# Reordering of the MLA front end, finer final chunk of the first output/PLE block, and a merged last window with late splits in the stick-breaking layer

A Trainium2 kernel in Tile, reviewed for correctness before it was run.

## The reference

~~~python
import math
import jax, jax.numpy as jnp
from jax import lax
import numpy as np
D_MODEL = 1024
BATCH = 1
SEQ = 512
DEPTH = 2
N_A = DEPTH // 2
N_B = DEPTH - N_A
PLE_DIM = 256
N_HEADS = 16
HEAD_DIM = 64
ROPE_DIM = 32
QK_DIM = HEAD_DIM + ROPE_DIM
Q_LORA = 384
KV_LORA = 256
MIX_WIDTH = N_HEADS * HEAD_DIM
MLA_IN = Q_LORA + KV_LORA + ROPE_DIM + MIX_WIDTH
SB_IN = 2 * MIX_WIDTH
ROPE_THETA = 10000.0
Q_BLOCK = 128
EPS = 1e-6
kernel_name = "yoco_mla_stickbreaking_hybrid"
def rmsnorm(x, g):
    xf = x.astype(jnp.float32)
    y = xf * lax.rsqrt(jnp.mean(xf * xf, axis=-1, keepdims=True) + EPS)
    return (y * g.astype(jnp.float32)).astype(x.dtype)
def rope(x, pos):
    half = ROPE_DIM // 2
    inv = 1.0 / (ROPE_THETA ** (jnp.arange(half, dtype=jnp.float32) / half))
    ang = pos.astype(jnp.float32)[..., None] * inv
    cos = jnp.cos(ang)[:, :, None, :]
    sin = jnp.sin(ang)[:, :, None, :]
    x1 = x[..., :half].astype(jnp.float32)
    x2 = x[..., half:].astype(jnp.float32)
    out = jnp.concatenate([x1 * cos - x2 * sin, x2 * cos + x1 * sin], axis=-1)
    return out.astype(x.dtype)
def _blocks(q):
    B, H, S, d = q.shape
    nb = S // Q_BLOCK
    return q.reshape(B, H, nb, Q_BLOCK, d).transpose(2, 0, 1, 3, 4), nb
def _unblocks(o):
    nb, B, H, qb, d = o.shape
    return o.transpose(1, 2, 0, 3, 4).reshape(B, H, nb * qb, d)
def causal_softmax_attention(q, k, v):
    S = q.shape[2]
    qb, nb = _blocks(q)
    s_idx = jnp.arange(S)
    scale = QK_DIM ** -0.5
    def one(args):
        qi, bi = args
        t_idx = bi * Q_BLOCK + jnp.arange(Q_BLOCK)
        logits = jnp.einsum('bhqd,bhkd->bhqk', qi, k,
                            preferred_element_type=jnp.float32) * scale
        mask = s_idx[None, :] <= t_idx[:, None]
        w = jax.nn.softmax(jnp.where(mask, logits, -jnp.inf), axis=-1)
        return jnp.einsum('bhqk,bhkd->bhqd', w.astype(v.dtype), v)
    return _unblocks(lax.map(one, (qb, jnp.arange(nb))))
def stick_breaking_attention(q, k, v):
    S = q.shape[2]
    qb, nb = _blocks(q)
    s_idx = jnp.arange(S)
    scale = HEAD_DIM ** -0.5
    def one(args):
        qi, bi = args
        t_idx = bi * Q_BLOCK + jnp.arange(Q_BLOCK)
        z = jnp.einsum('bhqd,bhkd->bhqk', qi, k,
                       preferred_element_type=jnp.float32) * scale
        mask = s_idx[None, :] < t_idx[:, None]
        log_beta = jax.nn.log_sigmoid(z)
        log_one_minus = jnp.where(mask, jax.nn.log_sigmoid(-z), 0.0)
        tail = lax.cumsum(log_one_minus, axis=log_one_minus.ndim - 1,
                          reverse=True) - log_one_minus
        a = jnp.where(mask, jnp.exp(log_beta + tail), 0.0)
        return jnp.einsum('bhqk,bhkd->bhqd', a.astype(v.dtype), v)
    return _unblocks(lax.map(one, (qb, jnp.arange(nb))))
def mla_layer(x, positions, ln_g, w_in, q_norm_g, kv_norm_g, w_q_up, w_kv_up,
              q_head_g, k_head_g, w_out):
    B, S, _ = x.shape
    h = rmsnorm(x, ln_g)
    proj = h @ w_in
    c_q, c_kv, k_rope, gate = jnp.split(
        proj, [Q_LORA, Q_LORA + KV_LORA, Q_LORA + KV_LORA + ROPE_DIM], axis=-1)
    q = (rmsnorm(c_q, q_norm_g) @ w_q_up).reshape(B, S, N_HEADS, QK_DIM)
    kv = (rmsnorm(c_kv, kv_norm_g) @ w_kv_up).reshape(B, S, N_HEADS, 2 * HEAD_DIM)
    k_nope, v = kv[..., :HEAD_DIM], kv[..., HEAD_DIM:]
    k = jnp.concatenate(
        [k_nope, jnp.broadcast_to(k_rope[:, :, None, :], (B, S, N_HEADS, ROPE_DIM))], axis=-1)
    q = rmsnorm(q, q_head_g)
    k = rmsnorm(k, k_head_g)
    q = jnp.concatenate([q[..., :HEAD_DIM], rope(q[..., HEAD_DIM:], positions)], axis=-1)
    k = jnp.concatenate([k[..., :HEAD_DIM], rope(k[..., HEAD_DIM:], positions)], axis=-1)
    o = causal_softmax_attention(q.transpose(0, 2, 1, 3), k.transpose(0, 2, 1, 3),
                                 v.transpose(0, 2, 1, 3))
    o = o.transpose(0, 2, 1, 3).reshape(B, S, MIX_WIDTH) * jax.nn.silu(gate)
    return x + o @ w_out
def sb_layer(x, k_sh, v_sh, ln_g, w_in, w_out):
    B, S, _ = x.shape
    h = rmsnorm(x, ln_g)
    q, gate = jnp.split(h @ w_in, [MIX_WIDTH], axis=-1)
    q = q.reshape(B, S, N_HEADS, HEAD_DIM).transpose(0, 2, 1, 3)
    o = stick_breaking_attention(q, k_sh, v_sh)
    o = o.transpose(0, 2, 1, 3).reshape(B, S, MIX_WIDTH) * jax.nn.silu(gate)
    return x + o @ w_out
def setup_inputs(seed: int = 0) -> dict:
    key = jax.random.key(seed)
    ks = jax.random.split(key, 24)
    def w(k, shape, fan_in):
        return jax.random.normal(k, shape, jnp.float32) * (fan_in ** -0.5)
    def gain(k, shape):
        return 1.0 + 0.02 * jax.random.normal(k, shape, jnp.float32)
    x = jax.random.normal(ks[0], (BATCH, SEQ, D_MODEL), jnp.float32)
    p = jax.random.normal(ks[1], (DEPTH, BATCH, SEQ, PLE_DIM), jnp.float32)
    offs = jax.random.randint(ks[2], (BATCH, 1), 0, 1024, dtype=jnp.int32)
    positions = offs + jnp.arange(SEQ, dtype=jnp.int32)[None, :]
    return {
        "x": x,
        "p": p,
        "positions": positions,
        "mla_ln_g": gain(ks[3], (N_A, D_MODEL)),
        "mla_w_in": w(ks[4], (N_A, D_MODEL, MLA_IN), D_MODEL),
        "mla_q_norm_g": gain(ks[5], (N_A, Q_LORA)),
        "mla_kv_norm_g": gain(ks[6], (N_A, KV_LORA)),
        "mla_w_q_up": w(ks[7], (N_A, Q_LORA, N_HEADS * QK_DIM), Q_LORA),
        "mla_w_kv_up": w(ks[8], (N_A, KV_LORA, N_HEADS * 2 * HEAD_DIM), KV_LORA),
        "mla_q_head_g": gain(ks[9], (N_A, QK_DIM)),
        "mla_k_head_g": gain(ks[10], (N_A, QK_DIM)),
        "mla_w_out": w(ks[11], (N_A, MIX_WIDTH, D_MODEL), MIX_WIDTH),
        "kv_ln_g": gain(ks[12], (D_MODEL,)),
        "w_kv_shared": w(ks[13], (D_MODEL, 2 * MIX_WIDTH), D_MODEL),
        "sb_ln_g": gain(ks[14], (N_B, D_MODEL)),
        "sb_w_in": w(ks[15], (N_B, D_MODEL, SB_IN), D_MODEL),
        "sb_w_out": w(ks[16], (N_B, MIX_WIDTH, D_MODEL), MIX_WIDTH),
        "ple_w_proj": w(ks[17], (DEPTH, PLE_DIM, D_MODEL), PLE_DIM),
        "ple_w_gate": w(ks[18], (DEPTH, D_MODEL, D_MODEL), D_MODEL),
    }
def reference(x, p, positions, mla_ln_g, mla_w_in, mla_q_norm_g, mla_kv_norm_g,
              mla_w_q_up, mla_w_kv_up, mla_q_head_g, mla_k_head_g, mla_w_out,
              kv_ln_g, w_kv_shared, sb_ln_g, sb_w_in, sb_w_out,
              ple_w_proj, ple_w_gate):
    B, S, _ = x.shape
    k_sh = v_sh = None
    for i in range(DEPTH):
        if i < N_A:
            x = mla_layer(x, positions, mla_ln_g[i], mla_w_in[i], mla_q_norm_g[i],
                          mla_kv_norm_g[i], mla_w_q_up[i], mla_w_kv_up[i],
                          mla_q_head_g[i], mla_k_head_g[i], mla_w_out[i])
        else:
            j = i - N_A
            x = sb_layer(x, k_sh, v_sh, sb_ln_g[j], sb_w_in[j], sb_w_out[j])
        x = x + jax.nn.sigmoid(x @ ple_w_gate[i]) * (p[i] @ ple_w_proj[i])
        if i == N_A - 1:
            kv = rmsnorm(x, kv_ln_g) @ w_kv_shared
            k_sh = kv[..., :MIX_WIDTH].reshape(B, S, N_HEADS, HEAD_DIM).transpose(0, 2, 1, 3)
            v_sh = kv[..., MIX_WIDTH:].reshape(B, S, N_HEADS, HEAD_DIM).transpose(0, 2, 1, 3)
    return x
_drawn_inputs = setup_inputs
def setup_inputs(seed=0):
    import zlib
    import numpy as np
    out = dict(_drawn_inputs(seed))
    spreads = {}
    factors = {'mla_ln_g': 8.0,
     'mla_q_norm_g': 8.0,
     'mla_kv_norm_g': 8.0,
     'mla_q_head_g': 8.0,
     'mla_k_head_g': 8.0,
     'kv_ln_g': 8.0,
     'sb_ln_g': 8.0}
    for name, (base, spread) in spreads.items():
        noise = np.random.default_rng([zlib.crc32(name.encode()), seed]).standard_normal(out[name].shape)
        drawn = base * np.exp(spread * noise) if base else spread * noise
        out[name] = __import__('jax').numpy.asarray(drawn.astype(out[name].dtype))
    for name, factor in factors.items():
        out[name] = (out[name] * factor).astype(out[name].dtype)
    return out
~~~

## The kernel before

This version passed the check below.

Parts that the change does not touch are left out, as marked.

~~~python
from contextlib import contextmanager
import concourse.bass as bass
from concourse import mybir
from concourse.masks import make_identity
F32 = mybir.dt.float32
F32R = mybir.dt.float32r
BF16 = mybir.dt.bfloat16
I32 = mybir.dt.int32
AF = mybir.ActivationFunctionType
ALU = mybir.AluOpType
AX = mybir.AxisListType
PSUM = bass.MemoryType.PSUM
DRAM = bass.MemoryType.DRAM
P = 128
S = 512
D = 1024
NK = D // P
NT = S // P
NH = 16
HD = 64
RD = 32
QK = HD + RD
QL = 384
KL = 256
GH = 4
NG = NH // GH
EPS = 1e-6
NEG = -1.0e30
NCOL = 29
C_LN, C_QN, C_KVN, C_KVLN, C_SBLN = 0, 8, 11, 13, 21
INV_FREQ = [1.0, 0.5623413324356079, 0.3162277638912201, 0.17782793939113617, 0.10000000149011612,
# ... lines 32 to 34 left out
PTC = 11 * P
WARM = 10
MLA_LEAD = (4, 4, 2)
MLA_PRIO = (50, 50, 50, 50)
MLA_FILL = (0, 100)
SB_PREP = 60
SPREAD = "gst"
SPREAD_PLE = "gsttt"
def _two_pi_parts():
# ... lines 44 to 46 left out
    for _ in range(2):
        e = math.floor(math.log2(abs(rest)))
        q = 2.0 ** (e - 11)
        c = round(rest / q) * q
        parts.append(c)
        rest -= c
    parts.append(rest)
    return parts
def f32(ap):
    return ap.bitcast(F32)
def trunk_kernel(tc, A):
    from contextlib import ExitStack
    with ExitStack() as ctx:
        Trunk(ctx, tc, A).run()
class Trunk:
    def __init__(self, ctx, tc, A):
        self.tc, self.nc, self.A = tc, tc.nc, A
        self.cp = ctx.enter_context(tc.tile_pool(name="cp", bufs=1))
        self.sp = ctx.enter_context(tc.tile_pool(name="sp", bufs=1))
        self.pp = ctx.enter_context(tc.tile_pool(name="pp", bufs=1, space=PSUM))
        self.dp = ctx.enter_context(tc.tile_pool(name="dp", bufs=1, space=DRAM))
        self.n = 0
        self.lin = False
        self.last_pe = None
    BUFS = {"A": 8, "B": 10, "qk": 8, "hat": 6, "gate": 8, "v": 2, "f": 6, "e": 8, "ws": 3, "wh": 3, "wl": 3, "R": 1,
            "sm": 16, "smg": 3, "g": 2, "s": 2, "t": 4}
    def t(self, shape, dt, tag):
        self.n += 1
        return self.sp.tile(shape, dt, tag=tag, name=f"{tag}{self.n}", bufs=self.BUFS[tag])
    def ps(self, shape, tag):
        self.n += 1
        return self.pp.tile(shape, F32, tag=tag, name=f"{tag}{self.n}", bufs=self.BUFS[tag])
    @contextmanager
    def pri(self, d):
        self.tc.cur_priority += d
        yield
        self.tc.cur_priority -= d
    def gps(self, shape):
        tag = self.cyc[0]
        self.cyc = self.cyc[1:] + tag
        return self.ps(shape, tag)
    def const(self, shape, dt, name):
        return self.cp.tile(shape, dt, tag=name, name=name)
    def pe(self, ins):
        if self.lin:
            if self.last_pe is not None:
                self.tc.add_manual_dep(ins.ins, self.last_pe.name,
# ... lines 94 to 96 left out
        return ins
    def mm(self, *a, **kw):
        return self.pe(self.nc.tensor.matmul(*a, **kw))
    def tr(self, *a):
        return self.pe(self.nc.tensor.transpose(*a))
    def mm3(self, ps, wh, wl, xh, xl, first, last):
        mm = self.mm
        mm(ps, lhsT=wh, rhs=xh, start=first, stop=False)
        mm(ps, lhsT=wh, rhs=xl, start=False, stop=False)
        mm(ps, lhsT=wl, rhs=xh, start=False, stop=last)
    def split_w(self, src, shape, lo_engine=None):
        nc = self.nc
        lo_engine = lo_engine or self.lo_engine
        wh = self.t(shape, F32R, "wh")
        wl = self.t(shape, F32R, "wl")
        nc.scalar.copy(out=wh, in_=src)
        lo_engine.tensor_tensor(out=wl, in0=src, in1=f32(wh), op=ALU.subtract)
        return wh, wl
    def load_w(self, src, shape):
        ws = self.t(shape, F32, "ws")
        self.nc.sync.dma_start(out=ws, in_=src)
        return ws
    def split_act(self, src, tag, scale=None, lo_engine=None):
        nc = self.nc
        if tag == "A":
            pair = self.t([P, 2, S], F32R, tag)
            hi, lo = pair[:, 0], pair[:, 1]
        else:
# ... lines 125 to 131 left out
        return hi, lo
    def gemm(self, w_dram, acts, evac, first=None):
        for m in range(w_dram.shape[0]):
            self.gemm_chunk(w_dram[m], m, acts, evac, k0=first(m) if first else 0)
# ... lines 136 to 138 left out
    def gemm_gen(self, w_dram, m, acts, evac, gain=None, k0=0, k1=NK, parts=1):
# ... lines 140 to 149 left out
        for i in range(parts):
# ... lines 151 to 158 left out
            with self.pri(-self.wp):
                evac(m, ps, cs) if parts > 1 else evac(m, ps)
    def row_of(self, col):
        nc = self.nc
        ps = self.ps([P, S], "t")
# ... lines 164 to 168 left out
    def setup(self):
# ... lines 170 to 185 left out
        nc.gpsimd.affine_select(out=self.mask[:, S - P:S], in_=self.mask[:, S - P:S], pattern=[[-1, P]],
                                compare_op=ALU.is_ge, fill=NEG, base=0, channel_multiplier=1)
        nc.gpsimd.affine_select(out=self.maskb[:, S - P:S], in_=self.maskb[:, S - P:S], pattern=[[-1, P]],
                                compare_op=ALU.not_equal, fill=1.0, base=0, channel_multiplier=1)
        self.maskp = self.const([P, 3 * P], BF16, "maskp")
        nc.vector.memset(self.maskp, 0.0)
        for c in (1, 2):
            d = self.maskp[:, c * P:(c + 1) * P]
            nc.gpsimd.affine_select(out=d, in_=d, pattern=[[-1, P]], compare_op=ALU.not_equal, fill=1.0, base=0,
                                    channel_multiplier=1)
        self.pt = []
        for i in range(2):
            pair = []
            for nm in "hl":
                t = self.const([P, PTC], F32R, f"pt{nm}{i}")
                nc.vector.memset(f32(t[:, 9 * P:10 * P]), 0.0)
                pair.append(t)
            self.pt.append(pair)
    def load_small(self):
        nc, A = self.nc, self.A
        self.hg = self.const([QK, 2], F32, "hg")
        nc.sync.dma_start(out=self.hg, in_=A["head_cols"])
        self.grow = self.const([P, 2 * RD], F32, "grow")
        nc.sync.dma_start(out=self.grow, in_=A["rope_gains"].to_broadcast((P, 2 * RD)))
        self.pos = self.const([P, NT], I32, "pos")
        nc.sync.dma_start(out=self.pos, in_=A["positions"])
    def rope_tables(self):
        nc = self.nc
        v = nc.vector
        H = RD // 2
        shp = [P, NT, H]
        inv = self.const([P, H], F32, "inv")
        for i, f in enumerate(INV_FREQ):
            nc.gpsimd.memset(inv[:, i:i + 1], f)
        posf = self.const([P, NT], F32, "posf")
        v.tensor_copy(out=posf, in_=self.pos)
        r = self.const(shp, F32, "ang")
        v.tensor_tensor(out=r, in0=posf.unsqueeze(2).to_broadcast(shp), in1=inv.unsqueeze(1).to_broadcast(shp),
                        op=ALU.mult)
        magic = 1.5 * 2.0 ** 23
        k = self.const(shp, F32, "turn")
        kh = self.const(shp, F32, "turnh")
        v.tensor_scalar(out=k, in0=r, scalar1=0.15915494309189535, scalar2=magic, op0=ALU.mult, op1=ALU.add)
        v.tensor_scalar(out=k, in0=k, scalar1=-magic, scalar2=None, op0=ALU.add)
        v.tensor_scalar(out=kh, in0=k, scalar1=1.0 / 2048, scalar2=magic, op0=ALU.mult, op1=ALU.add)
        v.tensor_scalar(out=kh, in0=kh, scalar1=-magic, scalar2=2048.0, op0=ALU.add, op1=ALU.mult)
        v.tensor_tensor(out=k, in0=k, in1=kh, op=ALU.subtract)
        for c in _two_pi_parts():
            for q in (kh, k):
                v.scalar_tensor_tensor(out=r, in0=q, scalar=-c, in1=r, op0=ALU.mult, op1=ALU.add)
        lim = 3.1415925
        v.tensor_scalar(out=r, in0=r, scalar1=lim, scalar2=-lim, op0=ALU.min, op1=ALU.max)
        cos, sin = k, kh
        nc.scalar.activation(sin, r, AF.Sin)
        v.scalar_tensor_tensor(out=r, in0=r, scalar=-1.0, in1=r, op0=ALU.mult, op1=ALU.max)
        v.tensor_scalar(out=r, in0=r, scalar1=-1.0, scalar2=1.5707963267948966, op0=ALU.mult, op1=ALU.add)
        nc.scalar.activation(cos, r, AF.Sin)
        self.tabs = []
        for i in range(2):
            ct = self.const([P, NT, RD], F32, f"ct{i}")
            st = self.const([P, NT, RD], F32, f"st{i}")
            g1 = self.grow[:, i * RD:i * RD + H].unsqueeze(1).to_broadcast(shp)
            g2 = self.grow[:, i * RD + H:(i + 1) * RD].unsqueeze(1).to_broadcast(shp)
            v.tensor_tensor(out=ct[:, :, 0:H], in0=cos, in1=g1, op=ALU.mult)
            v.tensor_tensor(out=ct[:, :, H:RD], in0=cos, in1=g2, op=ALU.mult)
            v.scalar_tensor_tensor(out=st[:, :, 0:H], in0=sin, scalar=-1.0, in1=g2, op0=ALU.mult, op1=ALU.mult)
            v.tensor_tensor(out=st[:, :, H:RD], in0=sin, in1=g1, op=ALU.mult)
            self.tabs.append((ct, st))
    def rope(self, out, x, ct, st):
        nc = self.nc
        H = RD // 2
        t1 = self.t(list(x.shape), F32, "f")
        if len(x.shape) == 4:
            ct, st = [a.unsqueeze(2).to_broadcast(x.shape) for a in (ct, st)]
        lo, hi = [(slice(None),) * (len(x.shape) - 1) + (q,) for q in (slice(0, H), slice(H, RD))]
        nc.gpsimd.tensor_tensor(out=t1[lo], in0=x[hi], in1=st[lo], op=ALU.mult)
        nc.gpsimd.tensor_tensor(out=t1[hi], in0=x[lo], in1=st[hi], op=ALU.mult)
        nc.gpsimd.tensor_tensor(out=out, in0=x, in1=ct, op=ALU.mult)
        nc.gpsimd.tensor_tensor(out=out, in0=out, in1=t1, op=ALU.add)
    def mla_in(self):
        nc, A = self.nc, self.A
        gc = self.const([P, NCOL], F32, "gc")
        self.gc = gc
        MC = (QL + KL) // P
        tags = "ggssttt"
        acc = [self.ps([P, S], x) for x in tags[:MC]]
        xacts = []
        sqx = self.t([P, S], F32, "f")
        xss = []
        def square(k):
            if k == 0:
                nc.scalar.activation(sqx, xss[k], AF.Square)
            else:
                sq = self.t([P, S], F32, "f")
                nc.scalar.activation(sq, xss[k], AF.Square)
                nc.gpsimd.tensor_tensor(out=sqx, in0=sqx, in1=sq, op=ALU.add)
        for k in range(NK):
            xg = self.t([P, S + 8], F32, "e")[:, 0:S + 1]
            nc.sync.dma_start(out=xg, in_=A["xT"][k])
            xs, gx = xg[:, 0:S], xg[:, S:S + 1]
            cuts = (0, P, QL + KL) if k == 0 else (0, QL + KL)
            ws = self.t([P, QL + KL], F32, "ws")
            for a, b in zip(cuts, cuts[1:]):
                nc.sync.dma_start(out=ws[:, a:b], in_=A["w_c"][k][:, a:b])
            if k == 2:
                nc.sync.dma_start(out=gc, in_=A["gain_cols"])
            if k == 0:
                xh, xl = self.split_act(xs, "A", scale=gx)
            wh = self.t([P, QL + KL], F32R, "wh")
            wl = self.t([P, QL + KL], F32R, "wl")
            for a, b in zip(cuts, cuts[1:]):
                nc.scalar.copy(out=wh[:, a:b], in_=ws[:, a:b])
                (nc.vector if k < 2 else nc.gpsimd).tensor_tensor(out=wl[:, a:b], in0=ws[:, a:b], in1=f32(wh[:, a:b]),
                                                                  op=ALU.subtract)
            if k > 0:
                xh, xl = self.split_act(xs, "A", scale=gx)
            xacts.append((xh, xl))
            for m in range(MC):
                self.mm3(acc[m], wh[:, m * P:(m + 1) * P], wl[:, m * P:(m + 1) * P], xh, xl, k == 0, k == NK - 1)
            xss.append(xs)
            if k > 0:
                square(k - 1)
        square(NK - 1)
        self.xacts = xacts
        self.load_small()
        sqs = []
        lats = []
        for m in range(MC):
            lats.append(self.split_act(acc[m], "B", scale=gc[:, C_QN + m:C_QN + m + 1]))
            if m in (0, QL // P):
                sq = self.t([P, S], F32, "f")
                nc.scalar.activation(sq, acc[m], AF.Square)
                sqs.append(sq)
            else:
                s2 = self.t([P, S], F32, "f")
                nc.scalar.activation(s2, acc[m], AF.Square)
                nc.gpsimd.tensor_tensor(out=sqs[-1], in0=sqs[-1], in1=s2, op=ALU.add)
        self.cq, self.ckv = lats[:QL // P], lats[QL // P:]
        sps = self.ps([P, 3, NT], "t")
        for i, sq in enumerate([sqx] + sqs):
            for t in range(NT):
                nc.tensor.matmul(sps[:, i, t:t + 1], lhsT=sq[:, t * P:(t + 1) * P], rhs=self.ones[:, 0:1],
                                 start=True, stop=True)
        st = self.const([P, 3, NT], F32, "stats")
        v = nc.vector
        v.tensor_copy(out=st, in_=sps)
        w = self.const([P, 8, NT], F32, "statw")
        vx, vq, vkv, exx, euq, t0, skv2, krc = [w[:, i] for i in range(8)]
        v.tensor_scalar(out=vx, in0=st[:, 0], scalar1=1.0 / D, scalar2=EPS, op0=ALU.mult, op1=ALU.add)
        v.tensor_scalar(out=exx, in0=vx, scalar1=EPS, scalar2=None, op0=ALU.mult)
        v.scalar_tensor_tensor(out=vq, in0=st[:, 1], scalar=1.0 / QL, in1=exx, op0=ALU.mult, op1=ALU.add)
        v.scalar_tensor_tensor(out=vkv, in0=st[:, 2], scalar=1.0 / KL, in1=exx, op0=ALU.mult, op1=ALU.add)
        v.tensor_scalar(out=euq, in0=vq, scalar1=EPS, scalar2=None, op0=ALU.mult)
        self.euq = euq
        sx = self.const([P, 2, NT], F32, "sxkv")
        nc.gpsimd.tensor_tensor(out=sx[:, 0], in0=vx, in1=self.mhalf.to_broadcast((P, NT)), op=ALU.pow)
        nc.gpsimd.tensor_tensor(out=sx[:, 1], in0=vkv, in1=self.mhalf.to_broadcast((P, NT)), op=ALU.pow)
        self.sx, self.skv = sx[:, 0], sx[:, 1]
        v.scalar_tensor_tensor(out=skv2, in0=self.skv, scalar=1.0 / QK, in1=self.skv, op0=ALU.mult, op1=ALU.mult)
        self.skv2 = skv2
        self.R1 = self.row_of(self.sx)
        self.krw = (t0, krc)
        hs = self.const([QK, 1], F32, "hs")
        nc.vector.memset(hs, QK ** -0.5)
        nc.vector.scalar_tensor_tensor(out=hs[0:HD], in0=self.hg[0:HD, 0:1], scalar=QK ** -0.5,
                                       in1=self.hg[0:HD, 1:2], op0=ALU.mult, op1=ALU.mult)
        self.hs = hs
    def k_rope(self):
        nc, v = self.nc, self.nc.vector
        t0, krc = self.krw
        ws = self.load_w(self.A["w_r"], [P, NK, RD])
        wr = self.t([P, NK, 2 * RD], F32R, "wh")
        nc.scalar.copy(out=wr[:, :, 0:RD], in_=ws)
        v.tensor_tensor(out=wr[:, :, RD:2 * RD], in0=ws, in1=f32(wr[:, :, 0:RD]), op=ALU.subtract)
        kt = self.ps([2 * RD, S], "t")
        for k in range(NK):
            for i, x in enumerate(self.xacts[k]):
                nc.tensor.matmul(kt, lhsT=wr[:, k], rhs=x, start=(k == 0 and i == 0), stop=(k == NK - 1 and i == 1))
        krt = self.t([2 * RD, S], F32, "f")
        nc.scalar.copy(out=krt, in_=kt)
        kps = self.ps([P, NT, 2 * RD], "t")
        for t in range(NT):
            nc.tensor.transpose(kps[:, t], krt[:, t * P:(t + 1) * P], self.ident[0:2 * RD, 0:2 * RD])
        kr = self.const([P, NT, RD], F32, "kr")
        nc.scalar.copy(out=kr, in_=kps[:, :, RD:2 * RD])
        v.tensor_tensor(out=kr, in0=kps[:, :, 0:RD], in1=kr, op=ALU.add)
        ksq = self.t([P, NT, RD], F32, "f")
        v.tensor_tensor(out=ksq, in0=kr, in1=kr, op=ALU.mult)
        v.tensor_reduce(t0, ksq, axis=AX.X, op=ALU.add)
        v.tensor_tensor(out=krc, in0=self.sx, in1=self.sx, op=ALU.mult)
        v.scalar_tensor_tensor(out=krc, in0=krc, scalar=1.0 / QK, in1=t0, op0=ALU.mult, op1=ALU.mult)
        v.tensor_scalar(out=krc, in0=krc, scalar1=EPS, scalar2=None, op0=ALU.add)
        self.krc = krc
        self.rope_tables()
        self.krot = self.const([P, NT, RD], F32, "krot")
        self.rope(self.krot, kr, *self.tabs[1])
    def gate_raw(self, R, tag):
        def evac(m, ps):
            g = self.t([P, S], F32, tag)
            self.nc.vector.tensor_tensor(out=g, in0=ps, in1=R, op=ALU.mult)
            self.gates[m] = g
        return evac
    def silu(self, m):
        nc = self.nc
        sg = self.t([P, S], F32, "f")
        nc.scalar.activation(sg, self.gates[m], AF.Sigmoid)
        nc.gpsimd.tensor_tensor(out=self.gates[m], in0=self.gates[m], in1=sg, op=ALU.mult)
    def gated(self, m):
        o = self.outs[m]
        e = self.nc.gpsimd if m < NK - 1 else self.nc.vector
        e.tensor_tensor(out=o, in0=o, in1=self.gates[m], op=ALU.mult)
        self.og[m] = self.split_act(o, "A")
    def mla_group(self, g, res):
        nc, A, v = self.nc, self.A, self.nc.vector
        with self.pri(-self.wp):
            wq = self.load_w(A["w_q"][g], [P, 3, GH * QK])
            wqh, wql = self.split_w(wq, [P, 3, GH * QK])
        qn = [self.t([P, NT, 2, QK], F32, "hat") for _ in range(2)]
        sm = self.t([P, 8, NT * GH], F32, "smg")
        ssq, uq, rq, ssk, uk, rk, fa, fb = [sm[:, i] for i in range(8)]
        for t in range(NT):
            ts = slice(t * P, (t + 1) * P)
            ps = self.gps([P, GH * QK])
            for k in range(3):
                ch, cl = self.cq[k]
                with self.pri(self.mp):
                    self.mm3(ps, ch[:, ts], cl[:, ts], wqh[:, k], wql[:, k], k == 0, k == 2)
                if k < 2:
                    yield
            sq = self.t([P, GH, QK], F32, "f")
            nc.scalar.activation(sq, ps, AF.Square)
            for i in range(2):
                nc.scalar.copy(out=qn[i][:, t].rearrange("p h d -> p (h d)"), in_=ps[:, 2 * i * QK:2 * (i + 1) * QK])
            v.tensor_reduce(ssq[:, t * GH:(t + 1) * GH], sq, axis=AX.X, op=ALU.add)
            if t < NT - 1:
                yield
        b4 = lambda a: a.unsqueeze(2).to_broadcast((P, NT, GH))
        r4 = lambda a: a.rearrange("p (t h) -> p t h", t=NT)
        with self.pri(0):
            v.scalar_tensor_tensor(out=r4(uq), in0=r4(ssq), scalar=1.0 / QK, in1=b4(self.euq), op0=ALU.mult, op1=ALU.add)
            nc.gpsimd.tensor_tensor(out=rq, in0=uq, in1=self.mhalf.to_broadcast((P, NT * GH)), op=ALU.pow)
            v.tensor_scalar(out=uq, in0=rq, scalar1=-1.0, scalar2=None, op0=ALU.mult)
            for i, q in enumerate(qn):
                self.rope(q[:, :, :, HD:QK], q[:, :, :, HD:QK], *self.tabs[0])
        yield
# ... lines 431 to 434 left out
        V = self.t([P, NT, GH, 2 * HD], F32R, "v")
        for t in range(NT):
            ts = slice(t * P, (t + 1) * P)
            ps = self.gps([P, 2, GH, HD])
            for k in range(2):
# ... lines 440 to 442 left out
                if k == 0:
                    yield
            sq = self.t([P, GH, HD], F32, "f")
            nc.scalar.activation(sq, ps[:, 0], AF.Square)
            for i in range(2):
                nc.scalar.copy(out=kn[i][:, t, :, 0:HD], in_=ps[:, 0, 2 * i:2 * i + 2])
# ... lines 449 to 546 left out
    def sb_group(self, g, res):
# ... lines 548 to 566 left out
        V = self.t([P, NT, GH, 2 * HD], F32R, "v")
# ... lines 568 to 574 left out
        for t in range(NT):
            ts = slice(t * P, (t + 1) * P)
            ps = self.gps([P, GH, HD])
            for k in range(NK):
                xh, xl = self.x2[k]
                wh, wl = halves[k // 4]
                self.mm3(ps, xh[:, ts], xl[:, ts], wh[:, k % 4], wl[:, k % 4], k == 0, k == NK - 1)
                if k % 2 and k < NK - 1:
                    yield
            self.v_evac(V[:, t], ps, self.r2[:, t:t + 1])
            yield
    def sb_scores(self, u, qs, ks):
# ... lines 587 to 589 left out
        for j, c0, nb in parts:
            for i, (q, k) in enumerate(terms):
                for hh in range(2):
                    rows = slice(hh * HD, (hh + 1) * HD)
                    self.mm(ps[hh][:, c0 * P:(c0 + nb) * P], lhsT=q[rows, j * P:(j + 1) * P],
                            rhs=k[rows, 0:nb * P], start=i == 0, stop=i == 2, tile_position=(hh * HD, 0))
        return ps
    def sb_front(self, u, ps):
        nc, v = self.nc, self.nc.vector
        n = (3, 3, 4)[u] * P
        mask = self.maskp if u == 0 else self.maskb[:, S - n:S]
# ... lines 601 to 609 left out
            for j, a, z in spans:
                nc.scalar.activation(b[:, a:z], p[:, a:z], AF.Sigmoid, scale=self.qsc[:, 1, j:j + 1])
            if u == 0:
                v.memset(b[:, 2 * P - 1:2 * P], 0.0)
        for om, b in zip(oms, bs):
            x = om[:, 0:n][:, ::-1]
            v.tensor_tensor_scan(out=x, data0=x, data1=mask[:, ::-1], initial=0.0, op0=ALU.mult, op1=ALU.max)
            nc.gpsimd.tensor_tensor(out=b[:, 0:n], in0=b[:, 0:n], in1=om[:, 1:n + 1], op=ALU.mult)
        return bs
    def sb_layer(self, windows, pair):
        NU = 3
        GS = NU * GH // 2
        N = NU * NH // 2
        bs, ready = {}, None
        for i in range(N + 2):
            n, gen = windows[min(i // GS, len(windows) - 1)]
            turns = GS if i < N else 2
            step = i % GS if i < N else i - N
            quota = n * (step + 1) // turns - n * step // turns
            marks = [quota * x // 6 for x in range(7)]
            if i == N:
                self.cyc = "gs"
            def fill(a, z):
                for _ in range(marks[z] - marks[a]):
                    next(gen, None)
            if i < N:
                m, u = divmod(i, NU)
                qs, ks, V = self.groups[i // GS]
                bs[i] = self.sb_front(u, self.sb_scores(u, qs[m], ks[m]))
            fill(0, 1)
            if ready is not None:
                self.av(2 * ready, self.groups[ready // 2][2])
            fill(1, 3)
            b = i - 1
            if 0 <= b < N:
                e = bs.pop(b)
                self.pt_evac(2 * (b // NU), b % NU, e[0])
            fill(3, 4)
            if ready is not None:
                self.av(2 * ready + 1, self.groups[ready // 2][2])
                pair(ready)
                ready = None
            fill(4, 5)
            if 0 <= b < N:
                self.pt_evac(2 * (b // NU) + 1, b % NU, e[1])
                if b % NU == NU - 1:
                    ready = b // NU
            fill(5, 6)
            if i < N and i % GS == GS - 1 or i == N + 1:
                for _ in gen:
                    pass
    def pp_gemm(self, i, halves=(0, 1), early="B"):
        nc, A = self.nc, self.A
        pacts = []
        ps = self.load_w(A["pT"][i], [P, 2, S])
        for k in range(2):
            pacts.append(self.split_act(ps[:, k], "B"))
        if halves[0] == 0:
            self.ppt = [None] * NK
        for half in halves:
            if half:
                big = self.t([P, NK // 2, S], F32, "v")
            wh, wl = self.split_w(self.load_w(A["w_pp"][i, half], [P, 4, 2, P]), [P, 4, 2, P])
            for mc in range(4):
# ... lines 674 to 679 left out
                o = self.t([P, S], F32, early) if half == 0 else big[:, mc]
                nc.scalar.copy(out=o, in_=ps)
                self.ppt[half * 4 + mc] = o
                yield
    def out_half(self, m, w_out, resid, tag):
        nc = self.nc
        def evac(m, ps):
            xs = self.t([P, S], F32, "f")
            nc.sync.dma_start(out=xs, in_=resid[m])
            self.part[m] = self.t([P, S], F32, tag)
            nc.vector.tensor_tensor(out=self.part[m], in0=ps, in1=xs, op=ALU.add)
        yield from self.gemm_gen(w_out[m], m, self.og, evac, k0=0, k1=NK // 2)
    def out_ple(self, i, w_out, resid, w_gate, finish, last_parts):
        nc, A, v = self.nc, self.A, self.nc.vector
        x1 = [None] * NK
        big = self.t([P, NK // 2, S], F32, "v")
        full = [big[:, m] if m < NK // 2 else self.t([P, S + 8], F32, "e")[:, 0:S] for m in range(NK)]
        def evac(m, ps):
            src = self.part.get(m)
            if src is None:
                src = self.t([P, S], F32, "f")
                nc.sync.dma_start(out=src, in_=resid[m])
            v.tensor_tensor(out=full[m], in0=ps, in1=src, op=ALU.add)
            x1[m] = self.split_act(full[m], ("qk", "gate"))
        self.lo_engine = v
        self.gemm(w_out, self.og, evac, lambda m: NK // 2 if m in self.part else 0)
        def evac2(m, ps, cs=slice(0, S)):
            g = self.t([P, S], F32, "f")[:, cs]
            nc.scalar.activation(g, ps, AF.Sigmoid)
            e = v if m >= NK - 3 else nc.gpsimd
# ... lines 710 to 714 left out
    def layer(self, windows, prep, front, pair, prep_lead, lead, av_lag, off):
        hp = self.tc.high_priority
        heads, es = {}, {}
        NS = NH * NT
        GS = GH * NT
        done = [0] * NG
        for i in range(-prep_lead, NS + lead + av_lag):
            ip = i + prep_lead
            if ip < NS:
                g = ip // GS
                if ip % NT == 0:
                    with hp(offset=off[0]):
                        heads[ip // NT] = prep(ip // NT, *self.groups[g])
                n, gen = windows[g]
                while done[g] * GS < n * (ip % GS + 1):
                    next(gen, None)
                    done[g] += 1
                if ip % GS == GS - 1:
                    for _ in gen:
                        pass
            if 0 <= i < NS:
# ... lines 736 to 743 left out
            c = b - av_lag
            if 0 <= c < NS and c % NT == NT - 1:
                h = c // NT
                with hp(offset=off[3]):
                    self.av(h, heads[h][-1])
                if h % 2:
                    pair(h // 2)
    def chain(self, *parts):
        for p in parts:
            yield from p
            yield
    def run(self):
        nc, A, v = self.nc, self.A, self.nc.vector
        self.lo_engine = nc.vector
        self.cyc = "g"
        self.wp, self.mp = 0, 0
        self.sb_lo = nc.vector
        self.xres = [A["xT"][m][:, 0:S] for m in range(NK)]
        self.setup()
        self.mla_in()
        self.gates, self.outs, self.og = [[None] * NK for _ in range(3)]
        self.groups = [[] for _ in range(NG)]
        self.out_tag = "f"
        self.part = {}
        def half(m):
            return self.out_half(m, A["w_o"][0], self.xres, "gate" if m < NK // 2 else "hat")
        def gates(*ms, silu=()):
            for m in ms:
                yield from self.gemm_gen(A["w_g"][m], m, self.xacts, self.gate_raw(self.R1, "gate"))
                yield
            for m in silu:
                self.silu(m)
        grp = lambda g: self.mla_group(g, self.groups[g])
        self.k_rope()
        self.cyc = SPREAD
        for _ in grp(0):
            pass
        for m in range(4):
            for _ in gates(m, silu=(m,)):
                pass
        embed = self.pp_gemm(0)
        def some(n):
            for _ in range(n):
                next(embed, None)
                yield
        windows = [(30, self.chain(grp(1), gates(4))),
                   (30, self.chain(grp(2), gates(5))),
                   (49, self.chain(grp(3), gates(6, 7, silu=range(4, 8)), half(0), half(1))),
                   (44, self.chain(some(5), *[half(m) for m in range(2, NK)], some(10)))]
        self.cyc = "g"
        self.wp, self.mp = MLA_FILL
        self.lo_engine = nc.gpsimd
        self.layer(windows, self.mla_prep, self.mla_front, self.gated, *MLA_LEAD, MLA_PRIO)
        self.cyc = SPREAD_PLE
        self.wp, self.mp = 0, 0
        for _ in embed:
            pass
        x2d = self.dp.tile([NK, P, S], F32, tag="x2d", name="x2d")
        self.x2 = [None] * NK
        sqs = []
        def fin0(m, x, cs):
            nc.sync.dma_start(out=x2d[m], in_=x)
            self.x2[m] = self.split_act(x, "A")
            if m == 0:
                sqs.append(self.t([P, S], F32, "f"))
                nc.scalar.activation(sqs[0], x, AF.Square)
            else:
                sq = self.t([P, S], F32, "f")
                nc.scalar.activation(sq, x, AF.Square)
                if m < NK - 2:
                    nc.gpsimd.tensor_tensor(out=sqs[0], in0=sqs[0], in1=sq, op=ALU.add)
                else:
                    sqs.append(sq)
        self.out_ple(0, A["w_o"][0], self.xres, A["w_pg"][0], fin0, 1)
        self.lin = True
        for _ in self.pp_gemm(1, (0,), "hat"):
            pass
        self.R2 = None
        self.r2 = r2 = self.const([P, NT], F32, "r2")
        self.late = []
        self.groups = [[] for _ in range(NG)]
        grp = lambda g: self.sb_group(g, self.groups[g])
        self.cyc = SPREAD_PLE
        first = grp(0)
        for _ in range(NK):
            next(first)
        sps = self.ps([P, NT], "t")
        for t in range(NT):
            for i, sq in enumerate(sqs):
                self.mm(sps[:, t:t + 1], lhsT=sq[:, t * P:(t + 1) * P], rhs=self.ones[:, 0:1], start=i == 0,
                        stop=i == len(sqs) - 1)
        v.tensor_scalar(out=r2, in0=sps, scalar1=1.0 / D, scalar2=EPS, op0=ALU.mult, op1=ALU.add)
        nc.gpsimd.tensor_tensor(out=r2, in0=r2, in1=self.mhalf.to_broadcast((P, NT)), op=ALU.pow)
        for _ in range(NK):
            next(first)
        self.R2 = self.row_of(r2)
        for f in self.late:
            f()
        self.qsc = self.const([P, 2, NT], F32, "qsc")
        for i, x in enumerate((-(HD ** -0.5), HD ** -0.5)):
            v.tensor_scalar(out=self.qsc[:, i], in0=r2, scalar1=x, scalar2=None, op0=ALU.mult)
        self.gates, self.outs, self.og = [[None] * NK for _ in range(3)]
        self.out_tag = "gate"
        gsb = self.gc[:, C_SBLN:C_SBLN + NK]
        def gate2(m):
            yield from self.gemm_gen(A["w_sg"][m], m, self.x2, self.gate_raw(self.R2, "f"), gsb)
            self.silu(m)
            if m in ready:
                self.gated(m)
        ready = set()
        def pair2(m):
            ready.add(m)
            if self.gates[m] is not None:
                self.gated(m)
        for _ in first:
            pass
        self.cyc = "g"
        self.part = {}
        windows = [(48, grp(1)),
                   (57, self.chain(gate2(0), grp(2))),
                   (57, self.chain(gate2(1), grp(3))),
                   (48, self.chain(*[gate2(m) for m in range(2, NK)])),
                   (8, self.pp_gemm(1, (1,)))]
        self.lin, self.wp = True, SB_PREP
        self.sb_layer(windows, pair2)
        self.lin, self.wp = False, 0
        self.cyc = SPREAD_PLE
        def fin1(m, x, cs):
            nc.sync.dma_start(out=A["out"][m][:, cs], in_=x)
        self.out_ple(1, A["w_o"][1], x2d, A["w_pg"][1], fin1, 2)
def pack(inp):
    import numpy as np
    f = {k: np.asarray(v) for k, v in inp.items()}
    c = np.ascontiguousarray
    def wst(w):
        k, m = w.shape
        return c(w.reshape(k // P, P, m // P, P).transpose(2, 1, 0, 3))
    def cols(g):
# ... lines 882 to 891 left out
    o["w_c"] = c(w[:, :QL + KL]).reshape(NK, P, QL + KL)
    o["w_r"] = c(w[:, QL + KL:QL + KL + RD].reshape(NK, P, RD).transpose(1, 0, 2))
    o["w_g"] = wst(w[:, QL + KL + RD:])
    o["w_q"] = c(f["mla_w_q_up"][0].reshape(3, P, NG, GH * QK).transpose(2, 1, 0, 3))
    kv = f["mla_w_kv_up"][0].reshape(2, P, NG, GH, 2, HD).transpose(2, 1, 0, 4, 3, 5)
    o["w_kv"] = c(kv).reshape(NG, P, 2, 2 * GH * HD)
    o["w_o"] = np.stack([wst(f["mla_w_out"][0]), wst(f["sb_w_out"][0])])
    o["w_pg"] = np.stack([wst(f["ple_w_gate"][i]) for i in range(2)])
    o["w_pp"] = np.stack([c(f["ple_w_proj"][i].reshape(2, P, 2, 4, P).transpose(2, 1, 3, 0, 4)) for i in range(2)])
    o["w_k"] = wst(f["w_kv_shared"][:, :D])
# ... lines 902 to 905 left out
def kernel(**inputs):
# ... lines 907 to 910 left out
    arrays = pack(inputs)
    nc = bacc.Bacc("TRN2", target_bir_lowering=False, num_devices=1, dynamic_dma_scratch_size=1024)
    A = {}
    for n, a in arrays.items():
        A[n] = nc.dram_tensor(f"in_{n}", a.shape, mybir.dt.from_np(a.dtype), kind="ExternalInput").ap()
    A["out"] = nc.dram_tensor("out", [NK, P, S], F32, kind="ExternalOutput").ap()
# ... lines 917 to 922 left out
~~~

## The change

The change shortens the serial stretches at the start, middle and end of the two-layer kernel. The front end now runs its TensorE work in written order. The raw rope-key projection comes first, then the statistics and rope tables, and the key rotation sits after the query half of the first MLA group; the gate row `R1` is built only when the gates need it. The last chunk of the first output/PLE block is processed in two column parts, so its split, square and store start earlier. The stick-breaking layer's last gates and the second half of the PLE projection share one eight-turn window, and the hi/lo splits of its gated outputs are held back to the tail.

~~~diff
--- before.py
+++ after.py
@@ -67,8 +67,9 @@
         self.dp = ctx.enter_context(tc.tile_pool(name="dp", bufs=1, space=DRAM))
         self.n = 0
         self.lin = False
         self.last_pe = None
+        self.later = None
     BUFS = {"A": 8, "B": 10, "qk": 8, "hat": 6, "gate": 8, "v": 2, "f": 6, "e": 8, "ws": 3, "wh": 3, "wl": 3, "R": 1,
             "sm": 16, "smg": 3, "g": 2, "s": 2, "t": 4}
     def t(self, shape, dt, tag):
         self.n += 1
@@ -235,12 +236,12 @@
                 v.scalar_tensor_tensor(out=r, in0=q, scalar=-c, in1=r, op0=ALU.mult, op1=ALU.add)
         lim = 3.1415925
         v.tensor_scalar(out=r, in0=r, scalar1=lim, scalar2=-lim, op0=ALU.min, op1=ALU.max)
         cos, sin = k, kh
-        nc.scalar.activation(sin, r, AF.Sin)
+        self.tc.keep_in_program_order(nc.scalar.activation(sin, r, AF.Sin))
         v.scalar_tensor_tensor(out=r, in0=r, scalar=-1.0, in1=r, op0=ALU.mult, op1=ALU.max)
         v.tensor_scalar(out=r, in0=r, scalar1=-1.0, scalar2=1.5707963267948966, op0=ALU.mult, op1=ALU.add)
-        nc.scalar.activation(cos, r, AF.Sin)
+        self.tc.keep_in_program_order(nc.scalar.activation(cos, r, AF.Sin))
         self.tabs = []
         for i in range(2):
             ct = self.const([P, NT, RD], F32, f"ct{i}")
             st = self.const([P, NT, RD], F32, f"st{i}")
@@ -320,13 +321,16 @@
                 s2 = self.t([P, S], F32, "f")
                 nc.scalar.activation(s2, acc[m], AF.Square)
                 nc.gpsimd.tensor_tensor(out=sqs[-1], in0=sqs[-1], in1=s2, op=ALU.add)
         self.cq, self.ckv = lats[:QL // P], lats[QL // P:]
+        self.sums = [sqx] + sqs
+    def stats(self):
+        nc = self.nc
         sps = self.ps([P, 3, NT], "t")
-        for i, sq in enumerate([sqx] + sqs):
+        for i, sq in enumerate(self.sums):
             for t in range(NT):
-                nc.tensor.matmul(sps[:, i, t:t + 1], lhsT=sq[:, t * P:(t + 1) * P], rhs=self.ones[:, 0:1],
-                                 start=True, stop=True)
+                self.mm(sps[:, i, t:t + 1], lhsT=sq[:, t * P:(t + 1) * P], rhs=self.ones[:, 0:1], start=True,
+                        stop=True)
         st = self.const([P, 3, NT], F32, "stats")
         v = nc.vector
         v.tensor_copy(out=st, in_=sps)
         w = self.const([P, 8, NT], F32, "statw")
@@ -342,31 +346,34 @@
         nc.gpsimd.tensor_tensor(out=sx[:, 1], in0=vkv, in1=self.mhalf.to_broadcast((P, NT)), op=ALU.pow)
         self.sx, self.skv = sx[:, 0], sx[:, 1]
         v.scalar_tensor_tensor(out=skv2, in0=self.skv, scalar=1.0 / QK, in1=self.skv, op0=ALU.mult, op1=ALU.mult)
         self.skv2 = skv2
-        self.R1 = self.row_of(self.sx)
         self.krw = (t0, krc)
         hs = self.const([QK, 1], F32, "hs")
         nc.vector.memset(hs, QK ** -0.5)
         nc.vector.scalar_tensor_tensor(out=hs[0:HD], in0=self.hg[0:HD, 0:1], scalar=QK ** -0.5,
                                        in1=self.hg[0:HD, 1:2], op0=ALU.mult, op1=ALU.mult)
         self.hs = hs
     def k_rope(self):
         nc, v = self.nc, self.nc.vector
-        t0, krc = self.krw
         ws = self.load_w(self.A["w_r"], [P, NK, RD])
         wr = self.t([P, NK, 2 * RD], F32R, "wh")
         nc.scalar.copy(out=wr[:, :, 0:RD], in_=ws)
         v.tensor_tensor(out=wr[:, :, RD:2 * RD], in0=ws, in1=f32(wr[:, :, 0:RD]), op=ALU.subtract)
         kt = self.ps([2 * RD, S], "t")
         for k in range(NK):
             for i, x in enumerate(self.xacts[k]):
-                nc.tensor.matmul(kt, lhsT=wr[:, k], rhs=x, start=(k == 0 and i == 0), stop=(k == NK - 1 and i == 1))
+                self.mm(kt, lhsT=wr[:, k], rhs=x, start=(k == 0 and i == 0), stop=(k == NK - 1 and i == 1))
         krt = self.t([2 * RD, S], F32, "f")
         nc.scalar.copy(out=krt, in_=kt)
+        self.krt = krt
+    def k_rotate(self):
+        nc, v = self.nc, self.nc.vector
+        t0, krc = self.krw
+        krt = self.krt
         kps = self.ps([P, NT, 2 * RD], "t")
         for t in range(NT):
-            nc.tensor.transpose(kps[:, t], krt[:, t * P:(t + 1) * P], self.ident[0:2 * RD, 0:2 * RD])
+            self.tr(kps[:, t], krt[:, t * P:(t + 1) * P], self.ident[0:2 * RD, 0:2 * RD])
         kr = self.const([P, NT, RD], F32, "kr")
         nc.scalar.copy(out=kr, in_=kps[:, :, RD:2 * RD])
         v.tensor_tensor(out=kr, in0=kps[:, :, 0:RD], in1=kr, op=ALU.add)
         ksq = self.t([P, NT, RD], F32, "f")
@@ -375,9 +382,8 @@
         v.tensor_tensor(out=krc, in0=self.sx, in1=self.sx, op=ALU.mult)
         v.scalar_tensor_tensor(out=krc, in0=krc, scalar=1.0 / QK, in1=t0, op0=ALU.mult, op1=ALU.mult)
         v.tensor_scalar(out=krc, in0=krc, scalar1=EPS, scalar2=None, op0=ALU.add)
         self.krc = krc
-        self.rope_tables()
         self.krot = self.const([P, NT, RD], F32, "krot")
         self.rope(self.krot, kr, *self.tabs[1])
     def gate_raw(self, R, tag):
         def evac(m, ps):
@@ -393,9 +399,16 @@
     def gated(self, m):
         o = self.outs[m]
         e = self.nc.gpsimd if m < NK - 1 else self.nc.vector
         e.tensor_tensor(out=o, in0=o, in1=self.gates[m], op=ALU.mult)
-        self.og[m] = self.split_act(o, "A")
+        if self.later is None:
+            self.og[m] = self.split_act(o, "A")
+        else:
+            self.later.append(m)
+    def split_later(self):
+        for m in self.later:
+            self.og[m] = self.split_act(self.outs[m], "A")
+        self.later = None
     def mla_group(self, g, res):
         nc, A, v = self.nc, self.A, self.nc.vector
         with self.pri(-self.wp):
             wq = self.load_w(A["w_q"][g], [P, 3, GH * QK])
@@ -621,11 +634,12 @@
         GS = NU * GH // 2
         N = NU * NH // 2
         bs, ready = {}, None
         for i in range(N + 2):
-            n, gen = windows[min(i // GS, len(windows) - 1)]
-            turns = GS if i < N else 2
-            step = i % GS if i < N else i - N
+            w = min(i // GS, len(windows) - 1)
+            n, gen = windows[w]
+            turns = GS if w < len(windows) - 1 else GS + 2
+            step = i - w * GS
             quota = n * (step + 1) // turns - n * step // turns
             marks = [quota * x // 6 for x in range(7)]
             if i == N:
                 self.cyc = "gs"
@@ -653,10 +667,12 @@
             if 0 <= b < N:
                 self.pt_evac(2 * (b // NU) + 1, b % NU, e[1])
                 if b % NU == NU - 1:
                     ready = b // NU
+                if i == N:
+                    self.split_later()
             fill(5, 6)
-            if i < N and i % GS == GS - 1 or i == N + 1:
+            if step == turns - 1:
                 for _ in gen:
                     pass
     def pp_gemm(self, i, halves=(0, 1), early="B"):
         nc, A = self.nc, self.A
@@ -759,8 +775,9 @@
         self.wp, self.mp = 0, 0
         self.sb_lo = nc.vector
         self.xres = [A["xT"][m][:, 0:S] for m in range(NK)]
         self.setup()
+        self.lin = True
         self.mla_in()
         self.gates, self.outs, self.og = [[None] * NK for _ in range(3)]
         self.groups = [[] for _ in range(NG)]
         self.out_tag = "f"
@@ -774,14 +791,22 @@
             for m in silu:
                 self.silu(m)
         grp = lambda g: self.mla_group(g, self.groups[g])
         self.k_rope()
+        self.stats()
+        self.rope_tables()
         self.cyc = SPREAD
-        for _ in grp(0):
+        first = grp(0)
+        for _ in range(3 * NT):
+            next(first)
+        self.k_rotate()
+        for _ in first:
             pass
+        self.R1 = self.row_of(self.sx)
         for m in range(4):
             for _ in gates(m, silu=(m,)):
                 pass
+        self.lin = False
         embed = self.pp_gemm(0)
         def some(n):
             for _ in range(n):
                 next(embed, None)
@@ -801,21 +826,24 @@
         x2d = self.dp.tile([NK, P, S], F32, tag="x2d", name="x2d")
         self.x2 = [None] * NK
         sqs = []
         def fin0(m, x, cs):
-            nc.sync.dma_start(out=x2d[m], in_=x)
-            self.x2[m] = self.split_act(x, "A")
-            if m == 0:
-                sqs.append(self.t([P, S], F32, "f"))
-                nc.scalar.activation(sqs[0], x, AF.Square)
+            nc.sync.dma_start(out=x2d[m][:, cs], in_=x)
+            if self.x2[m] is None:
+                pair = self.t([P, 2, S], F32R, "A")
+                self.x2[m] = (pair[:, 0], pair[:, 1])
+                if m == 0 or m >= NK - 2:
+                    sqs.append(self.t([P, S], F32, "f"))
+            hi, lo = [q[:, cs] for q in self.x2[m]]
+            nc.scalar.copy(out=hi, in_=x)
+            v.tensor_tensor(out=lo, in0=x, in1=f32(hi), op=ALU.subtract)
+            if m == 0 or m >= NK - 2:
+                nc.scalar.activation(sqs[-1][:, cs], x, AF.Square)
             else:
                 sq = self.t([P, S], F32, "f")
                 nc.scalar.activation(sq, x, AF.Square)
-                if m < NK - 2:
-                    nc.gpsimd.tensor_tensor(out=sqs[0], in0=sqs[0], in1=sq, op=ALU.add)
-                else:
-                    sqs.append(sq)
-        self.out_ple(0, A["w_o"][0], self.xres, A["w_pg"][0], fin0, 1)
+                nc.gpsimd.tensor_tensor(out=sqs[0], in0=sqs[0], in1=sq, op=ALU.add)
+        self.out_ple(0, A["w_o"][0], self.xres, A["w_pg"][0], fin0, 2)
         self.lin = True
         for _ in self.pp_gemm(1, (0,), "hat"):
             pass
         self.R2 = None
@@ -861,10 +889,10 @@
         self.part = {}
         windows = [(48, grp(1)),
                    (57, self.chain(gate2(0), grp(2))),
                    (57, self.chain(gate2(1), grp(3))),
-                   (48, self.chain(*[gate2(m) for m in range(2, NK)])),
-                   (8, self.pp_gemm(1, (1,)))]
+                   (52, self.chain(*[gate2(m) for m in range(2, NK)], self.pp_gemm(1, (1,))))]
+        self.later = []
         self.lin, self.wp = True, SB_PREP
         self.sb_layer(windows, pair2)
         self.lin, self.wp = False, 0
         self.cyc = SPREAD_PLE
~~~

## The check

The check is the build for the chip, then a run in the instruction-level simulator with its race detector on. The run must end, and the outputs must be finite and agree with the reference within bounds. The ways it can end:

A. it passes
B. a data race: two accesses to the same memory (SBUF, PSUM or DRAM) that nothing orders, a PSUM bank conflict among them
C. a semaphore race: a wait that different increments can meet, or an increment or clear that is not ordered with a wait and can change what the wait sees
D. deadlock or hang: instructions wait on each other for ever, whether the build finds the cycle, the simulator stops, or the run times out
E. NaN or inf turns up in an output or on the way
F. wrong values: finite, but they differ from the reference by more than the check allows
G. a read of memory that was never written or still holds another tile's data, or an access out of bounds
H. the build refuses the kernel: no space, an operand or instruction that the hardware rules do not allow, or a check of the builder such as low-precision accumulation
I. the chip stops the program with an error

## The review, before the run

**Front-end data flow.** `stats()` defines `sx`, `skv`, `skv2`, `euq`, `krw` and `hs`, and `rope_tables()` defines `tabs`. Both are called before `first = grp(0)`. `k_rope` no longer unpacks `krw`, so running it before `stats` is legal. `k_rotate` needs `krt`, `sx`, `krw` and `tabs[1]`, and all of them exist by then.

`for _ in range(3 * NT): next(first)` makes 12 steps. The query loop yields 3+3+3+2 = 11 times, and the 12th yield follows `self.rope(q...)`. The generator therefore stops just before the K/V half, where `krc` and `krot` are first wanted. `R1` is built before any `gates(m)` generator body runs. Safe.

**TensorE chain in phase 0.** Each edge added by `pe` points backwards in emission order. Such a chain can only deadlock if the written order itself runs out of slots.
- Tag `f` (6): at `krt`, the live tiles are `sqx`, two `sqs` and `krt`, so 4. After `stats`, the live tiles are `krt`, one `sq` and rope temporaries.
- PSUM: `acc` takes g,g,s,s,t. `kt`, `sps`, `kps` and the row tile use `t` (4) one after another.
- Tag `hat`: two `qn`, presumably joined by two `kn`, against 6.
- `A` and `e` hold 8 each, as before.

Turning `lin` off and on again leaves at worst an old predecessor in `last_pe`, which is a backward edge too.

**PSUM flags.** Each matmul of the statistics tile is its own `start=True, stop=True`, so clearing the bank's bits loses no partial sum. The `r2` sums still run one column at a time, over three tiles.

**`fin0` in parts.** Parts of one `m` are consecutive. `sqs` is appended once per `m` in {0, 6, 7}, under `if self.x2[m] is None`. `sqs[-1][:, cs]` is thus the right tile, and the parts cover all columns. Hi is an ACT copy into F32R, and lo is a DVE subtract into F32R. The DRAM store uses the same `cs`, and `x2d` is a tracked tile.

For m = 1..5 the square is written to a full `[P, S]` tile from `x`. That is legal only if those chunks are not split. The argument name `last_parts` says so, but the line is not shown. If m = 5 were split, the build would reject the shapes.

**Stick-breaking windows.** GS = 6, N = 24, and i runs 0..25. With four windows, w = 3 covers i = 18..25, `turns` is 8 and `step` is 0..7. Quotas of 52 over 8 turns give 6 or 7 steps. `step == turns - 1` drains windows 0..2 at i = 5, 11 and 17, and window 3 at i = 25. Groups are therefore complete before `self.groups[i // GS]` reads them.

**Late splits.** `pair(m)` falls at i = 3m + 4, so pair 6 is at 22 and pair 7 at 25. `split_later` runs once at i = 24, where b = 23 satisfies the enclosing test, and it sets `later` to `None`. Anything gated afterwards (m = 7, or a late gate) splits at once. Each `og[m]` is made exactly once.

Slots are as follows.
- `outs` hold at most 8 `gate` tiles, and `gate` has 8. The gates of this layer use `f`.
- `og` needs `A` slots that `x2` holds until `gate2(7)`. No matmul before `out_ple` reads `og`, so the wait has no cycle. The old order waited the same way.
- `v` (2): when the PLE half writes `big`, V2 is dead (last use i = 19) and only V3 is live.
- PSUM tag `s` joins `cyc` only at i = N, after the last scores.

**Synchronisation.** Cross-engine waits remain Tile's. The manual edges order one engine only.

**Numerics.** The arithmetic is unchanged; only the order and the column cut differ.

**Least trusted.** `self.tc.keep_in_program_order(...)` is not visible anywhere else, so its existence and argument type rest on the author. If it pins the Sin calls among ACT instructions, every earlier ACT instruction can complete, so it adds no cycle. The hidden `last_parts` line comes next.

Chances: A 0.86, B 0.01, C 0.01, D 0.04, E 0.005, F 0.015, G 0.01, H 0.045, I 0.005.

Forecast: A

## The result

The version passed the check. It also gave the right result on a Trainium2 chip.

## Why

The run decides the outcome: the build accepted the kernel, the simulator ended with its race detector on, the values agreed, and a Trainium2 chip gave the right result. Below are the lines that appear to carry this. None of the slips named was run.

**Front end.** `self.stats()` and `self.rope_tables()` both precede `first = grp(0)`, so `euq`, `krw` and `tabs` exist when the group's generator body starts. `k_rope` lost its line `t0, krc = self.krw`, which allows it to run before `stats`. The query loop yields 3, 3, 3 and 2 times, 11 in all, and the twelfth yield follows the rope of the two `qn` tiles. `range(3 * NT)` is 12, so `self.k_rotate()` is written between the query half and the key half. Had the old unpacking line stayed in `k_rope`, building the kernel would have stopped on a missing attribute.

**Order on TensorE.** With `self.lin = True` set before `mla_in`, each matmul routed through `pe` gets an edge to the one written before it. Such edges point backwards in code order. They could close a cycle only if some instruction, a matmul or one that feeds a matmul, needed a slot whose release depends on an instruction written later. On the lines shown, `kt`, `sps` and `kps` pass one after another through the four `t` slots, and `krt` holds one of six `f` slots until `k_rotate`.

**Column parts in `fin0`.** The pair and the sum tile are created only under `if self.x2[m] is None`, and for the last chunk every write in `fin0` uses `cs`. For the last chunk, both parts go to the same `sqs[-1]`. With the `append` outside that guard, the last chunk would own two half-written tiles, and the sum matmuls would read columns never written. Chunks 1 to 5 square `x` into a full-width tile, so they must not be cut. The line in `out_ple` that decides this is left out above.

**Merged window.** N is 24 and GS is 6. The last window covers i = 18 to 25 with `turns` 8, and `step = i - w * GS` runs 0 to 7. `step == turns - 1` thus drains windows at i = 5, 11, 17 and 25. Had `step` stayed `i % GS`, it would never reach 7, and the last window would lose its final drain.

**Late splits.** `split_later` runs at i = 24, where b = 23 passes the enclosing test. Pair 7 comes at i = 25. `self.later = None` makes `gated` split that one at once; without the reset, `og[7]` would stay `None` when the output product asks for it.

The old quotas suggest about eight steps per gate, and 44 of the 52 steps are written before `split_later`. In code order some of gate 7's matmuls then follow the splits, although they still hold `x2` slots of tag `A`. On the lines printed, no matmul of this layer before `out_ple` reads its `og`, so the splits can wait for them without a cycle. The 8 `A` slots were also contended before the change, when splits came even earlier.

If each of the eight entries of `outs` is one tile of `out_tag` (the line that creates them is left out), their extended life needs at most eight `gate` tiles, and `BUFS` gives eight.

**Not settled.** What `keep_in_program_order` does is not printed; the pass shows only that the call is accepted and harmless here. The exact yields of `gemm_gen` are not printed either.

## On a chip

A simulator pass does not by itself show what the chip does with PSUM status bits left by an earlier kernel, which the Trainium skill's PSUM page says persist within a process; the changed matmuls whose flags are printed open each accumulation with `start`. Here the chip gave the right result, but how many runs, and after which earlier kernels, is not shown.

## The review in hindsight

The forecast of A was right. The deciding steps were counts. One was "step == turns - 1 drains windows 0..2 at i = 5, 11 and 17, and window 3 at i = 25". The other placed pair 7 one trip after `split_later`, so that "Each `og[m]` is made exactly once". The argument that no matmul before `out_ple` reads `og` closed the `A`-slot suspicion.

Two steps were thinner than they read. The `A` argument did not place `split_later` against gate 7's matmuls; the quota of 52 over eight turns puts it after 44 steps, and at about eight steps per gate part of that gate is still to come. That does not change the conclusion. Also, "If m = 5 were split, the build would reject the shapes" is a guess about the builder that no run tested. The review did mark the hidden `last_parts` line and the unseen scheduling call as the places that rest on trust.

## What to carry to other kernels

When a window or loop is merged, recompute the step, quota and drain trips with real numbers, and check that every deferred item is handled once, those that arrive after the flush included. When a producer is cut into column parts, check that the tiles that collect the parts are created once per chunk and that every write to them carries the slice. When work is deferred, recount the slots whose tiles now live longer, and ask whether the waiting writer feeds anything that the slot's holders need.
